# A change to a kernel

A Trainium2 kernel in Tile for eight cores. Each change is traced through the code before it is run; then its result is given, and at the end why.

## The inputs

From the reference program:

~~~python
D_MODEL = 1024
BATCH = 1
SEQ = 2048
DEPTH = 1
CHUNK = 64
MIX_WIDTH = D_MODEL
RWKV_WIDTH = 512
RWKV_HEAD = 64
RWKV_HEADS = RWKV_WIDTH // RWKV_HEAD
DECAY_LORA = 64
AAA_LORA = 64
GATE_LORA = 128
SGU_WIDTH = MIX_WIDTH - RWKV_WIDTH
SGU_GROUPS = 8
SGU_BLOCK = 2 * CHUNK
RWKV_IN = 3 * RWKV_WIDTH + DECAY_LORA + AAA_LORA + GATE_LORA
IN_WIDTH = RWKV_IN + 2 * SGU_WIDTH
MEM_LEN = 256
XA_HEADS = 4
XA_HEAD_DIM = D_MODEL // XA_HEADS
D_FF = ((8 * D_MODEL // 3 + 255) // 256) * 256
RMS_EPS = 1e-6
LN_EPS = 1e-5
LNX_EPS = 64e-5
kernel_name = "hybrid_rwkv7_gmlp_memxattn_block"
~~~

The reference program's inputs, by name, type and shape, before any split over the cores:

~~~text
x: bfloat16 [1, 2048, 1024]
mem: bfloat16 [1, 256, 1024]
norm1_g: bfloat16 [1, 1024]
w_in: bfloat16 [1, 1024, 2816]
shift_mu: bfloat16 [1, 1792]
w0: bfloat16 [1, 512]
w_lora_up: bfloat16 [1, 64, 512]
a0: bfloat16 [1, 512]
a_lora_up: bfloat16 [1, 64, 512]
g_lora_up: bfloat16 [1, 128, 512]
k_k: bfloat16 [1, 512]
k_a: bfloat16 [1, 512]
r_k: bfloat16 [1, 8, 64]
lnx_w: bfloat16 [1, 512]
lnx_b: bfloat16 [1, 512]
sgu_ln_w: bfloat16 [1, 512]
sgu_ln_b: bfloat16 [1, 512]
w_spatial: bfloat16 [1, 8, 128, 128]
b_spatial: bfloat16 [1, 8, 128]
w_out: bfloat16 [1, 1024, 1024]
norm2_g: bfloat16 [1, 1024]
mem_norm_g: bfloat16 [1, 1024]
wq_x: bfloat16 [1, 1024, 1024]
wk_x: bfloat16 [1, 1024, 1024]
wv_x: bfloat16 [1, 1024, 1024]
wo_x: bfloat16 [1, 1024, 1024]
norm3_g: bfloat16 [1, 1024]
w_gate: bfloat16 [1, 1024, 2816]
w_up: bfloat16 [1, 1024, 2816]
w_down: bfloat16 [1, 2816, 1024]
norm_f_g: bfloat16 [1024]
~~~

## The kernel

This version passes the check below. Parts that the changes do not touch are left out, as marked.

~~~python
import ml_dtypes
import numpy as np
from concourse import bass, mybir
from concourse.replica_groups import get_cc_xor_peer_info
AF = mybir.ActivationFunctionType
ALU = mybir.AluOpType
BF, HF, F32 = mybir.dt.bfloat16, mybir.dt.float16, mybir.dt.float32
AX = mybir.AxisListType
GROUPS = [list(range(8))]
ES = 0.6065306597126334
PA = dict(xp=(0, 8), g1=(8, 8), mu=(16, 14), a0=(30, 4), k_k=(34, 4), k_a=(38, 4))
PB = dict(r_k=(0, 4), lnx_w=(4, 4), lnx_b=(8, 4), g2=(12, 8))
def input_shard_spec():
    quad = ("core_a", "core_b")
    return {
        "mem": (None, "hbm", None),
        "wq_x": (None, None, quad),
        "wk_x": (None, None, quad),
        "wv_x": (None, None, quad),
        "wo_x": (None, quad, None),
    }
def _consts():
    p = np.arange(128)
    i128 = np.eye(128)
    same = (p[:, None] // 64 == p[None, :] // 64).astype(np.float64)
# ... lines 26 to 41 left out
def kernel(tc, ins, outs):
# ... lines 43 to 46 left out
    mm = nc.tensor.matmul
    ctx = []
    def enter(c):
        ctx.append(c)
        return c.__enter__()
    ps_pool = enter(tc.psum_pool(name="ps", bufs=6))
    cp = enter(tc.sbuf_pool(name="cp", bufs=1))
    def psum(shape=(128, 512), dt=F32):
        return ps_pool.tile(list(shape), dt, name="ps", tag="ps")
    LOW = 1500
    def psf(shape=(128, 512), dt=F32):
        return ps_pool.tile(list(shape), dt, name="pf", tag="pf", bufs=2)
    def P(shape, dt, name, pool=None, **k):
        return (pool or cp).tile(list(shape), dt, name=name, **k)
    wp = enter(tc.sbuf_pool(name="wp", bufs=2))
    rw = enter(tc.sbuf_pool(name="rw", bufs=1))
    sp = enter(tc.sbuf_pool(name="sp", bufs=1))
    def R(shape, dt, name, **k):
        return rw.tile(list(shape), dt, name=name, **k)
    onesr = R([1, 128], BF, "onesr")
    nc.gpsimd.memset(onesr[:], 1.0)
    E1 = R([128, 4, 4, 66], BF, "E1")
# ... lines 69 to 82 left out
    nc.sync.dma_start(out=xm[:], in_=mtab[bass.ds(pid, 1), :].to_broadcast([128, 1]))
    def load_par(tile_, tab, nm, src, eng):
        o, n = tab[nm]
        eng.dma_start(out=tile_[o:o + n, :], in_=src.rearrange("(c p) -> c p", p=128))
    for nm, src in (("g1", "norm1_g"), ("mu", "shift_mu"), ("a0", "a0"), ("k_k", "k_k"), ("k_a", "k_a")):
# ... lines 88 to 90 left out
    wins = P([128, 8, 1024], BF, "wins", tag="big16")
# ... lines 92 to 101 left out
    I128, BONES, CMAT = cst[:, 0:128], cst[:, 128:256], cst[:, 256:384]
    I2, STRICT, INCL = cst[:, 384:448], cst[:, 448:512], cst[:, 512:576]
    MASKA = cst[:, 448:576]
    LM = [cst[:, 576 + 64 * i:640 + 64 * i] for i in range(6)]
    LMT0 = cst[:, 960:1024]
    IND = cst[:, 1024:1026]
    UBD = cst[:, 1026:1154]
    nhalf = P([128, 16], F32, "nhalf")
    nc.vector.memset(nhalf[:], -0.5)
    ones = P([128, 128], F32, "ones")
    nc.vector.memset(ones[:], 1.0)
    idh = P([128, 128], HF, "idh")
    nc.vector.tensor_copy(idh[:], I128)
    def nosync(later, first):
        tc.add_manual_dep(later.ins, first.ins.name, mybir.DependencyInfo(mybir.DependencyClass.NoSync, mybir.DependencyReason.DATA))
    def rms_rstd(src, n, name, pool, eps=1e-6, after=None):
        junk = pool.tile([128, 1024], BF, name="junk", tag="junk")
        ss = pool.tile([128, 1], F32, name="ss", tag="ss")
        sq = nc.scalar.activation(junk[0:n, :], src, AF.Square, accum_out=ss[0:n, :])
        if after is not None:
            nosync(sq, after)
        ms = pool.tile([128, 1], F32, name="ms", tag="ms")
        nc.vector.tensor_scalar(ms[0:n, :], ss[0:n, :], 1.0 / 1024, eps, ALU.mult, ALU.add)
        rs = pool.tile([128, 1], F32, name=name)
        nc.gpsimd.tensor_tensor(rs[0:n, :], ms[0:n, :], nhalf[0:n, 0:1], op=ALU.pow)
        return rs
    xnT = P([128, 8, 258], HF, "xnT")
    def norm_xn(src, rs, g):
        xn = wp.tile([128, 1024], HF, name="xn", tag="xn")
        for e in range(2):
            sl = slice(e * 512, e * 512 + 512)
            if g is None:
                if e:
                    nc.scalar.activation(xn[:, sl], src[:, sl], AF.Identity, scale=rs[:])
                else:
                    nc.vector.tensor_scalar(xn[:, sl], src[:, sl], rs[:], None, ALU.mult)
            else:
                nc.vector.scalar_tensor_tensor(xn[:, sl], src[:, sl], rs[:], g[:, sl], ALU.mult, ALU.mult)
        return xn
    def norm_T(src, n, rs, g, dst_fn, name, ps_fn=psum):
        xn = norm_xn(src, rs, g)
        tp = ps_fn((128, 8, 128), HF)
        for k in range(8):
            nc.tensor.transpose(tp[:, k, :], xn[:, k * 128:(k + 1) * 128], idh[:])
        dst_fn(tp)
    def put_x(i):
        def f(tp):
            nc.scalar.copy(xnT[:, 0:4, 1 + i * 128:129 + i * 128], tp[:, 0:4, :])
            nc.vector.tensor_copy(xnT[:, 4:8, 1 + i * 128:129 + i * 128], tp[:, 4:8, :])
        return f
    rs1 = [rms_rstd(xt[:, i, :], 128, f"rs1_{i}", wp) for i in range(2)]
    xg = [R([128, 1024], F32, f"xg{i}", tag=("cum" if i else "thw")) for i in range(2)]
    for i in range(2):
        for e in range(2):
            sl = slice(e * 512, e * 512 + 512)
            nc.vector.tensor_tensor(xg[i][:, sl], xt[:, i, sl], gbc[:, sl], op=ALU.mult)
    for i in range(2):
        norm_T(xg[i], 128, rs1[i], None, put_x(i), "xn")
    pps = psum((128, 64), BF)
    nc.tensor.transpose(pps[:, 0:42], parA[:], I128[0:42, 0:42])
    pvA = P([128, 42], F32, "pvA")
    nc.vector.tensor_copy(pvA[:], pps[:, 0:42])
# ... lines 164 to 168 left out
    xms = P([128, 1], F32, "xms")
    nc.vector.tensor_scalar(xms[:], pxs[:, 0:1], 1.0 / 1024, 1e-6, ALU.mult, ALU.add)
    rsp = P([128, 1], F32, "rsp")
    nc.gpsimd.tensor_tensor(rsp[:], xms[:], nhalf[:, 0:1], op=ALU.pow)
    nc.vector.tensor_tensor(rsp[:], rsp[:], xm[:], op=ALU.mult)
    nc.vector.scalar_tensor_tensor(xnT[:, :, 0], pvA[:, 0:8], rsp[:], pvA[:, 8:16], ALU.mult, ALU.mult)
    pvB = P([128, 20], F32, "pvB")
    def prms(nm):
        tab, t = (PA, pvA) if nm in PA else (PB, pvB)
        o, n = tab[nm]
        return t[:, o:o + n]
    def prm(nm, i):
        return prms(nm)[:, i:i + 1]
    omu = P([128, 14], F32, "omu")
    nc.vector.tensor_scalar(omu[:], prms("mu"), -1.0, 1.0, ALU.mult, ALU.add)
# ... lines 184 to 188 left out
    for nm, src in (("lnx_w", "lnx_w"), ("lnx_b", "lnx_b"), ("g2", "norm2_g")):
        load_par(parB, PB, nm, ins[src][0], nc.sync)
    nc.sync.dma_start(out=parB[0:4, :], in_=ins["r_k"][0].rearrange("(c h) n -> c (h n)", h=2))
    memt = R([128, 1024], BF, "memt")
    nc.sync.dma_start(out=memt[:], in_=ins["mem"][0])
    mgb = R([128, 1024], BF, "mgb")
# ... lines 195 to 198 left out
    q64 = lambda p: slice(p * 64, p * 64 + 64)
    def wcol(c, k):
        if 4 <= c < 12:
            return wkv[:, k, (c - 4) * 128:(c - 3) * 128]
        c = c if c < 4 else c - 8
        return wrg[:, k, c * 128:(c + 1) * 128]
    def zchunk(c, dst, filler=False):
        ps = psf() if filler else psum()
        for k in range(8):
            mm(ps[:, 0:257], lhsT=wcol(c, k), rhs=xnT[:, k, 0:257], start=(k == 0), stop=(k == 7))
        tmp = wp.tile([128, 256], F32, name="ztmp", tag="w1f" if filler else "w1")
        nc.scalar.activation(tmp[:], ps[:, 1:257], AF.Identity, scale=omu[:, c:c + 1])
        nc.vector.scalar_tensor_tensor(dst, ps[:, 0:256], prm("mu", c), tmp[:], ALU.mult, ALU.add)
    h12 = R([128, 256], HF, "h12")
    h13 = R([128, 256], HF, "h13")
# ... lines 214 to 217 left out
    E3 = R([128, 4, 4, 64], BF, "E3", tag="E3")
    DT = R([128, 4, 4], F32, "DT")
    kT = R([128, 4, 256], HF, "kT", tag="kT")
    vT = R([128, 4, 256], HF, "vT")
    rT = R([128, 4, 256], HF, "rT")
# ... lines 223 to 225 left out
    AR = R([128, 4, 2, 4, 64], BF, "AR")
# ... lines 227 to 231 left out
    v4 = lambda t: t[:].rearrange("p j (c t) -> p j c t", c=4)
    AB = R([128, 2, 2, 2, 2, 64], BF, "AB")
    RB = R([128, 2, 2, 2, 2, 64], BF, "RB")
    AK = R([128, 2, 2, 2, 2, 64], BF, "AK", tag="cum")
    RK = R([128, 2, 2, 2, 2, 64], BF, "RK")
    M = [R([128, 8, 64], BF, f"M{g}") for g in range(2)]
    MT = [R([128, 8, 64], BF, f"MT{g}", tag=("T1", "T01")[g]) for g in range(2)]
    X = [R([128, 8, 64], BF, f"X{g}") for g in range(2)]
    XT = [R([128, 8, 64], BF, f"XT{g}") for g in range(2)]
    i2b = I2.unsqueeze(1).to_broadcast([128, 8, 64])
    pX = [None, None]
    pXT = [None, None]
    def lmb(m, n=8):
        return m.unsqueeze(1).to_broadcast([128, n, 64])
    zchunk(4, kT[:, 0, :])
    zchunk(5, kT[:, 1, :])
    for tau in range(2):
# ... lines 249 to 261 left out
        for j2 in range(2):
# ... lines 263 to 267 left out
        lastE = nc.scalar.activation(E3[:, js], pcv, AF.Exp, scale=ES)
# ... lines 269 to 273 left out
        for tau in range(2):
# ... lines 275 to 287 left out
        for j2 in range(2):
# ... lines 289 to 296 left out
        for hp in range(2):
# ... lines 298 to 353 left out
    RHS = R([128, 2, 2, 2, 2, 128], BF, "RHS")
    bht = R([128, 2, 4, 128], BF, "bht")
    kht = R([128, 2, 4, 128], BF, "kht")
    vt = R([128, 2, 4, 128], BF, "vt")
    flat = lambda t: t[:].rearrange("p j c t -> p j (c t)")
    for tau in range(2):
# ... lines 360 to 363 left out
        tp = psf((128, 4, 128), BF)
        for j in range(4):
            nc.tensor.transpose(tp[:, j, :], AR[:, j, 0].rearrange("p c t -> p (c t)")[:, tau * 128:(tau + 1) * 128], I128)
        for hp in range(2):
            nc.scalar.copy(RHS[:, :, hp, tau, :, 0:64], tp[:, :, hp * 64:(hp + 1) * 64].rearrange("p (g b) c -> p g b c", g=2))
        tpb = psf((128, 2, 4, 128), BF)
        for j in range(4):
            nc.tensor.transpose(tpb[:, 0, j, :], flat(beh)[:, j, tau * 128:(tau + 1) * 128], I128)
        for j in range(4):
            nc.tensor.transpose(tpb[:, 1, j, :], flat(kth)[:, j, tau * 128:(tau + 1) * 128], I128)
        nc.vector.tensor_copy(bht[:, tau], tpb[:, 0])
        nc.scalar.copy(kht[:, tau], tpb[:, 1])
    for g in range(2):
        pk_ = [psf(), None]
        for hp in range(2):
            f = q64(hp)
            if hp:
                pk_[1] = psf()
            for tau in range(2):
                for j2 in range(2):
                    j = 2 * g + j2
                    o = (tau * 2 + j2) * 64
                    for p in range(2):
                        mm(pk_[hp][q64(p), o:o + 64], lhsT=kt[f, j, tau * 2 + p, :], rhs=AR[f, j, 0, tau * 2 + p, :], start=True, stop=True)
            nc.vector.tensor_tensor(AK[:, g, hp].rearrange("p a b c -> p (a b) c"), pk_[hp][:, 0:256].rearrange("p (u c) -> p u c", u=4), lmb(STRICT, 4), op=ALU.mult)
    for g in range(2):
        pa = psf()
        for u in range(8):
            hp, tau, j2 = u // 4, (u // 2) % 2, u % 2
            for p in range(2):
                mm(pa[q64(p), u * 64:u * 64 + 64], lhsT=AK[q64(p), g, hp, tau, j2, :], rhs=vt[q64(p), tau, 2 * g + j2, q64(hp)], start=True, stop=True)
        nc.scalar.copy(RHS[:, g].rearrange("p h a b c -> p (h a b) c")[:, :, 64:128], pa[:].rearrange("p (u c) -> p u c", u=8))
    pps2 = psf((128, 64), BF)
    nc.tensor.transpose(pps2[:, 0:20], parB[:], I128[0:20, 0:20])
    nc.vector.tensor_copy(pvB[:], pps2[:, 0:20])
    g2s = P([128, 8], F32, "g2s")
    nc.vector.tensor_scalar(g2s[:], prms("g2"), 1.0 / 16.0, None, ALU.mult)
    with tc.high_priority(offset=-LOW):
        wsr = R([128, 8, 128], BF, "wsr", tag="kT")
        nc.sync.dma_start(out=wsr[:], in_=ins["w_spatial"][0].rearrange("g i j -> i g j"))
        bsp = sp.tile([8, 2, 128], BF, name="bsp")
        for i in range(2):
            nc.sync.dma_start(out=bsp[:, i, :], in_=ins["b_spatial"][0])
        lwb = sp.tile([128, 2, 512], BF, name="lwb")
        nc.sync.dma_start(out=lwb[:, 0, :], in_=ins["sgu_ln_w"][0:1, :].to_broadcast([128, 512]))
        nc.sync.dma_start(out=lwb[:, 1, :], in_=ins["sgu_ln_b"][0:1, :].to_broadcast([128, 512]))
        sel = sp.tile([8, 4, 128], BF, name="sel")
        nc.gpsimd.memset(sel[:], 1.0)
        nc.gpsimd.affine_select(out=sel[:].rearrange("g j (a b) -> g j a b", a=2), in_=sel[:].rearrange("g j (a b) -> g j a b", a=2),
                                pattern=[[-2, 4], [-1, 2], [0, 64]], compare_op=ALU.is_equal, fill=0.0, base=0, channel_multiplier=1)
        wsT = R([128, 8, 128], BF, "wsT", tag="kap")
        tw = psf((128, 8, 128), BF)
        for g in range(8):
            nc.tensor.transpose(tw[:, g, :], wsr[:, g, :], I128)
        nc.vector.tensor_copy(wsT[:], tw[:])
        nc.gpsimd.affine_select(out=wsT[:], in_=wsT[:], pattern=[[0, 8], [1, 128]], compare_op=ALU.is_ge, fill=0.0, base=0, channel_multiplier=-1)
        uT = R([128, 4, 256], HF, "uT", tag="tha")
        vn = R([128, 2, 512], HF, "vn")
        gvv = R([128, 2, 512], F32, "gvv", tag="thw")
        for tau in range(2):
            pv2 = psf()
            for k in range(8):
                mm(pv2[:], lhsT=xnT[:, k, 1 + tau * 128:129 + tau * 128], rhs=wins[:, k, 512:1024], start=(k == 0), stop=(k == 7))
            nc.scalar.activation(gvv[:, tau, :], pv2[:], AF.Gelu_apprx_tanh)
        for jj in range(2):
            pu = psf()
            for j2 in range(2):
                j = jj * 2 + j2
                for k in range(8):
                    mm(pu[:, j2 * 256:(j2 + 1) * 256], lhsT=wins[:, k, j * 128:128 + j * 128], rhs=xnT[:, k, 1:257], start=(k == 0), stop=(k == 7))
            nc.scalar.activation(uT[:, 2 * jj:2 * jj + 2, :], pu[:].rearrange("p (a b) -> p a b", a=2), AF.Gelu_apprx_tanh)
        for tau in range(2):
            bst = sp.tile([128, 6], F32, name=f"bst{tau}")
            nc.vector.bn_stats(bst[:], gvv[:, tau, :])
            mv = sp.tile([128, 2], F32, name=f"mv{tau}")
            nc.vector.bn_aggr(mv[:], bst[:])
            ve = sp.tile([128, 1], F32, name=f"ve{tau}")
            nc.vector.tensor_scalar(ve[:], mv[:, 1:2], 1e-5, None, ALU.add)
            rl = sp.tile([128, 1], F32, name=f"rl{tau}")
            nc.gpsimd.tensor_tensor(rl[:], ve[:], nhalf[:, 0:1], op=ALU.pow)
            vc = sp.tile([128, 512], HF, name=f"vc{tau}")
            nc.vector.tensor_scalar(vc[:], gvv[:, tau, :], mv[:, 0:1], rl[:], ALU.subtract, ALU.mult)
            nc.vector.tensor_tensor(vc[:], vc[:], lwb[:, 0, :], op=ALU.mult)
            nc.vector.tensor_tensor(vn[:, tau, :], vc[:], lwb[:, 1, :], op=ALU.add)
        ym = P([128, 8, 256], HF, "ym")
        for j in range(4):
            pmx = psf()
            mm(pmx[:, 0:256], lhsT=sel[:, j, :], rhs=bsp[:].rearrange("g a b -> g (a b)"), start=True, stop=False, skip_group_check=True)
            for tau in range(2):
                for a in range(2):
                    g = 2 * j + a
                    mm(pmx[q64(a), tau * 128:(tau + 1) * 128], lhsT=vn[:, tau, g * 64:(g + 1) * 64], rhs=wsT[:, g, :],
                       start=False, stop=True, skip_group_check=True)
            nc.vector.tensor_tensor(ym[:, 4 + j, :], pmx[:, 0:256], uT[:, j, :], op=ALU.mult)
        wout = P([128, 8, 1024], BF, "wout", tag="big16")
        nc.sync.dma_start(out=wout[:], in_=ins["w_out"][0].rearrange("(k p) n -> p k n", p=128))
    with tc.high_priority(offset=-LOW):
        kvw = P([128, 4, 2048], BF, "kvw", tag="A")
        wk, wv, wq = (kvw[:, i].rearrange("p (k n) -> p k n", k=8) for i in range(3))
        wo = kvw[:, 3].rearrange("p (k n) -> p k n", k=2)
        for d_, nm in ((wk, "wk_x"), (wv, "wv_x"), (wq, "wq_x"), (wo, "wo_x")):
            nc.sync.dma_start(out=d_, in_=ins[nm][0].rearrange("(k p) n -> p k n", p=128))
        gv = R([128, 2048], HF, "gv")
        mT = R([128, 8, 128], HF, "mT", tag="E3")
        def put_m(tp):
            nc.vector.tensor_copy(mT[:], tp[:])
        rsm = rms_rstd(memt[:], 128, "rsm", wp, after=lastE)
        norm_T(memt[:], 128, rsm, mgb, put_m, "mem", psf)
        KT = R([128, 2, 128], HF, "KT")
        VT = R([128, 2, 128], HF, "VT")
        for w_, d_ in ((wk, KT), (wv, VT)):
            pk = psf()
            for d in range(2):
                for k in range(8):
                    mm(pk[:, d * 128:(d + 1) * 128], lhsT=w_[:, k, d * 128:(d + 1) * 128], rhs=mT[:, k, :], start=(k == 0), stop=(k == 7))
            nc.vector.tensor_copy(d_[:], pk[:, 0:256].rearrange("p (a b) -> p a b", a=2))
        wqT = R([128, 2, 1024], BF, "wqT", tag="thw")
        for d in range(2):
            tq = psf((128, 8, 128), BF)
            for k in range(8):
                nc.tensor.transpose(tq[:, k, :], wq[:, k, d * 128:(d + 1) * 128], I128)
            nc.scalar.copy(wqT[:, d, :], tq[:].rearrange("p k c -> p (k c)"))
        for hh in range(2):
            pg = psf()
            for kk in range(4):
                k = hh * 4 + kk
                for d in range(2):
                    mm(pg[:, kk * 128:(kk + 1) * 128], lhsT=wqT[:, d, k * 128:(k + 1) * 128], rhs=KT[:, d, :], start=(d == 0), stop=(d == 1))
            nc.vector.tensor_tensor(gv[:, hh * 512:hh * 512 + 512].rearrange("p (k c) -> p k c", k=4), pg[:].rearrange("p (k c) -> p k c", k=4),
                                    g2s[:, hh * 4:hh * 4 + 4].unsqueeze(2).to_broadcast([128, 4, 128]), op=ALU.mult)
        for e in range(2):
            pv_ = psf()
            for d in range(2):
                mm(pv_[:], lhsT=VT[:, d, :], rhs=wo[:, d, e * 512:(e + 1) * 512], start=(d == 0), stop=(d == 1))
            nc.scalar.copy(gv[:, 1024 + e * 512:1536 + e * 512], pv_[:])
    Z = R([128, 2, 2, 2, 2, 128], BF, "Z")
    for g in range(2):
        for hp in range(2):
            pz = psum()
            for w in range(4):
                for p in range(2):
                    mm(pz[q64(p), w * 128:(w + 1) * 128], lhsT=XT[g][q64(p), hp * 4 + w, :], rhs=RHS[q64(p), g, hp, w // 2, w % 2, :], start=True, stop=True)
            (nc.vector.tensor_copy if hp else nc.scalar.copy)(Z[:, g, hp].rearrange("p a b c -> p (a b) c"), pz[:].rearrange("p (w c) -> p w c", w=4))
    Zu = lambda p, hp, tau, j, a: Z[q64(p), j // 2, hp, tau, j % 2, a * 64:a * 64 + 64]
    RBu = lambda p, hp, tau, j: RB[q64(p), j // 2, hp, tau, j % 2, :]
    ARKu = lambda p, hp, tau, j: RK[q64(p), j // 2, hp, tau, j % 2, :]
    Dg = R([128, 4, 4, 64], BF, "Dg")
    for c in range(4):
        nc.gpsimd.tensor_tensor(Dg[:, c], I2.unsqueeze(1).to_broadcast([128, 4, 64]), DT[:, :, c:c + 1].to_broadcast([128, 4, 64]), op=ALU.mult)
    PT = R([128, 4, 4, 64], BF, "PT", tag="kth")
    T1 = R([128, 4, 128], BF, "T1", tag="T1")
    T01 = R([128, 4, 128], BF, "T01", tag="T01")
    P2 = R([128, 4, 64], BF, "P2")
    Q2 = R([128, 4, 64], BF, "Q2")
    W01 = R([128, 4, 64], BF, "W01")
    W23 = R([128, 4, 64], BF, "W23")
    Q = R([128, 3, 4, 64], F32, "Q")
    jv = lambda ap: ap.rearrange("p (j c) -> p j c", j=4)
    for p in range(2):
        if p == 0:
            pp0 = psum()
            for tau in range(2):
                for j in range(4):
                    for hp in range(2):
                        mm(pp0[q64(hp), (tau * 4 + j) * 64:(tau * 4 + j) * 64 + 64], lhsT=bht[0:64, tau, j, q64(hp)], rhs=Zu(0, hp, tau, j, 0), start=True, stop=True)
            nc.vector.tensor_tensor(T1[:, :, 0:64], jv(pp0[:, 0:256]), Dg[:, 0], op=ALU.add)
            nc.vector.tensor_tensor(P2[:], jv(pp0[:, 256:512]), Dg[:, 2], op=ALU.add)
        ppt = psum()
        for tau in range(2):
# ... lines 533 to 536 left out
        for tau in range(2):
            nc.vector.tensor_tensor(PT[:, tau * 2 + p], jv(ppt[:, tau * 256:(tau + 1) * 256]), Dg[:, tau * 2 + p], op=ALU.add)
        pq = psum()
        for tau in range(2):
# ... lines 541 to 545 left out
        if p == 0:
            nc.scalar.copy(T1[:, :, 64:128], jv(pq[:, 0:256]))
            nc.scalar.copy(Q2[:], jv(pq[:, 256:512]))
        else:
            nc.scalar.copy(Q[:, 0:2].rearrange("p a j c -> p (a j c)"), pq[:])
    pta, ptb, pwb = psum(), psum(), psum()
    for j in range(4):
        for hp in range(2):
            h = q64(hp)
            mm(pwb[h, 256 + j * 64:320 + j * 64], lhsT=P2[h, j, :], rhs=PT[h, 3, j, :], start=True, stop=True)
            mm(pta[h, j * 128:(j + 1) * 128], lhsT=PT[h, 1, j, :], rhs=T1[h, j, :], start=True, stop=True)
            mm(ptb[h, j * 64:(j + 1) * 64], lhsT=PT[h, 3, j, :], rhs=Q2[h, j, :], start=True, stop=True)
            mm(pwb[h, j * 64:(j + 1) * 64], lhsT=T1[h, j, 0:64], rhs=PT[h, 1, j, :], start=True, stop=True)
    ptv = jv(pta[:])
    nc.scalar.copy(W23[:], jv(pwb[:, 256:512]))
    nc.vector.tensor_tensor(T01[:, :, 64:128], ptv[:, :, 64:128], Q[:, 0], op=ALU.add)
    nc.scalar.copy(T01[:, :, 0:64], ptv[:, :, 0:64])
    nc.vector.tensor_tensor(Q[:, 2], jv(ptb[:, 0:256]), Q[:, 1], op=ALU.add)
    nc.scalar.copy(W01[:], jv(pwb[:, 0:256]))
    send = R([128, 4, 128], BF, "send")
    pse = psum()
    for j in range(4):
        for hp in range(2):
            h = q64(hp)
            mm(pse[h, j * 128:j * 128 + 64], lhsT=T01[h, j, 0:64], rhs=W23[h, j, :], start=True, stop=True)
            mm(pse[h, j * 128 + 64:j * 128 + 128], lhsT=W23[h, j, :], rhs=T01[h, j, 64:128], start=True, stop=True)
    psv = jv(pse[:])
    nc.scalar.copy(send[:, :, 0:64], psv[:, :, 0:64])
    nc.vector.tensor_tensor(send[:, :, 64:128], psv[:, :, 64:128], Q[:, 2], op=ALU.add)
    Sall = R([128, 8, 4, 64], BF, "Sall", tag="Sall")
    nc.gpsimd.memset(Sall[:, 0], 0.0)
    st_all = R([128, 8, 4, 128], BF, "st_all", tag="st_all")
    with tc.collective(replica_groups=GROUPS, shared_outs=[st_all[:]], sems=1, stream="st") as cc:
        (recv,) = cc.sems
        inc = cc.remote_dma_broadcast_einops(st_all[:].rearrange("p r j c -> p r (j c)"), send[:].rearrange("p j c -> p (j c)"),
                                             remote_sem=recv, repeat="R p f -> S p R f")
        st_trig = cc.triggers[-1]
        cc.wait_inc(recv, inc, acquire=[st_all[:]])
    for j in range(4):
        zchunk(j, rT[:, j, :], True)
        nc.vector.tensor_tensor(AR[:, j, 1], v4(rT)[:, j], E1[:, j, :, 1:65], op=ALU.mult)
    zchunk(13, h13[:], True)
    for src, dst in ((be, RB), (kt, RK)):
        for g in range(2):
            for hp in range(2):
                f = q64(hp)
                prb = psf()
                for tau in range(2):
                    for j2 in range(2):
                        j = 2 * g + j2
                        o = (tau * 2 + j2) * 64
                        for p in range(2):
                            mm(prb[q64(p), o:o + 64], lhsT=src[f, j, tau * 2 + p, :], rhs=AR[f, j, 1, tau * 2 + p, :], start=True, stop=True)
                nc.vector.tensor_tensor(dst[:, g, hp].rearrange("p a b c -> p (a b) c"), prb[:, 0:256].rearrange("p (u c) -> p u c", u=4), lmb(INCL, 4), op=ALU.mult)
    R2 = R([128, 4, 4, 64], BF, "R2")
    pY = [psum(), psum()]
    for p in range(2):
        pr = psum()
        for tau in range(2):
            for j in range(4):
                o = (tau * 4 + j) * 64
                for hp in range(2):
                    mm(pr[q64(hp), o:o + 64], lhsT=Zu(p, hp, tau, j, 0), rhs=RBu(p, hp, tau, j), start=True, stop=True)
        for tau in range(2):
            c = tau * 2 + p
            nc.vector.tensor_tensor(R2[:, :, c, :], pr[:, tau * 256:(tau + 1) * 256].rearrange("p (j c) -> p j c", j=4), AR[:, :, 1, c, :], op=ALU.add)
        for tau in range(2):
            for j in range(4):
                o = (tau * 4 + j) * 64
                for hp in range(2):
                    mm(pY[p][q64(hp), o:o + 64], lhsT=Zu(p, hp, tau, j, 1), rhs=RBu(p, hp, tau, j),
                       start=(tau == 0 and j == 0), stop=False, skip_group_check=True)
                    mm(pY[p][q64(hp), o:o + 64], lhsT=vt[q64(p), tau, j, q64(hp)], rhs=ARKu(p, hp, tau, j),
                       start=False, stop=False, skip_group_check=True)
    nc.scalar.activation(h13[:], h13[:], AF.Tanh, scale=0.5)
    nc.vector.tensor_scalar(h13[:], h13[:], 0.5, 0.5, ALU.mult, ALU.add)
    brk = sp.tile([128, 4, 128], BF, name="brk")
    nc.gpsimd.tensor_tensor(brk[:], BONES.unsqueeze(1).to_broadcast([128, 4, 128]), prms("r_k").unsqueeze(2).to_broadcast([128, 4, 128]), op=ALU.mult)
    gT = R([128, 4, 256], HF, "gT")
    for jj in range(2):
        psg = psf()
        for j2 in range(2):
            j = jj * 2 + j2
            mm(psg[:, j2 * 256:(j2 + 1) * 256], lhsT=glora[:, j * 128:(j + 1) * 128], rhs=h13[:], start=True, stop=True)
        nc.scalar.copy(gT[:, 2 * jj:2 * jj + 2, :], psg[:, :].rearrange("p (a b) -> p a b", a=2))
    nc.gpsimd.tensor_tensor(k2[:], rT[:], k2[:], op=ALU.mult)
    gw = R([128, 4, 256], BF, "gw")
    gb = R([128, 4, 256], BF, "gb")
    for j in range(4):
        pb = psf()
        mm(pb[:, 0:256], lhsT=brk[:, j, :], rhs=k2[:, j, :], start=True, stop=True)
        bo = wp.tile([128, 256], F32, name="bo", tag="w1f")
        nc.vector.tensor_tensor(bo[:], pb[:, 0:256], vT[:, j, :], op=ALU.mult)
        nc.vector.scalar_tensor_tensor(gb[:, j, :], bo[:], prm("lnx_b", j), gT[:, j, :], ALU.add, ALU.mult)
        nc.vector.tensor_scalar(gw[:, j, :], gT[:, j, :], prm("lnx_w", j), None, ALU.mult)
    ev = P([128, 8, 1024], HF, "ev", tag="A")
    evv = P([128, 8, 1024], HF, "evv", tag="B")
    for buf, src, st in ((ev, gv[:, 0:1024], "gG"), (evv, gv[:, 1024:2048], "gV")):
        with tc.collective(replica_groups=GROUPS, shared_outs=[buf[:]], sems=1, stream=st) as cc:
            inc = cc.remote_dma_broadcast_einops(buf[:], src, remote_sem=cc.sems[0], repeat="R p f -> S p R f")
            nosync(cc.triggers[-1], st_trig)
            cc.wait_inc(cc.sems[0], inc, acquire=[buf[:]])
    hi = tc.high_priority(offset=2500)
    hi.__enter__()
    nc.vector.tensor_copy(Sall[:, 1], st_all[:, 0, :, 64:128])
    for q in range(1, 7):
        pf = psum()
        for j in range(4):
            for hp in range(2):
                mm(pf[q64(hp), j * 64:j * 64 + 64], lhsT=st_all[q64(hp), q, j, 0:64], rhs=Sall[q64(hp), q, j, :], start=True, stop=True)
        nc.vector.tensor_tensor(Sall[:, q + 1], pf[:, 0:256].rearrange("p (j c) -> p j c", j=4), st_all[:, q, :, 64:128], op=ALU.add)
    pidv = nc.vector.partition_id()
    Sc = [R([128, 4, 64], BF, f"Sc{c}") for c in range(4)]
    nc.vector.tensor_copy(Sc[0][:].unsqueeze(1), Sall[:, bass.ds(pidv, 1), :, :])
    for c, w_, b_, q_ in ((1, PT[:, 0], 0, T1[:, :, 64:128]), (2, W01[:], 0, T01[:, :, 64:128]), (3, PT[:, 2], 2, Q2[:])):
        pf = psum()
        for j in range(4):
            for hp in range(2):
                mm(pf[q64(hp), j * 64:j * 64 + 64], lhsT=w_[q64(hp), j, :], rhs=Sc[b_][q64(hp), j, :], start=True, stop=True)
        nc.vector.tensor_tensor(Sc[c][:], jv(pf[:, 0:256]), q_, op=ALU.add)
    hi.__exit__(None, None, None)
    po = [[psf(), psf()], [psum(), psum()]]
    with tc.high_priority(offset=-LOW):
        for i in range(2):
            for e in range(2):
                for kk in (4, 5, 6, 7):
                    mm(po[i][e][:], lhsT=ym[:, kk, i * 128:(i + 1) * 128], rhs=wout[:, kk, e * 512:(e + 1) * 512], start=(kk == 4), stop=False)
    hi = tc.high_priority(offset=200)
    hi.__enter__()
    epsx = P([128, 1], F32, "epsx")
    nc.vector.memset(epsx[:], 64e-5)
# ... lines 677 to 679 left out
    for tau in range(2):
        for p in range(2):
            c = tau * 2 + p
            for j in range(4):
                o = (tau * 4 + j) * 64
                for hp in range(2):
                    mm(pY[p][q64(hp), o:o + 64], lhsT=Sc[c][q64(hp), j, :], rhs=R2[q64(hp), j, c, :], start=False, stop=True, skip_group_check=True)
            pyv = pY[p][:, tau * 256:(tau + 1) * 256].rearrange("p (j t) -> p j t", j=4)
            nc.scalar.activation(y2[:, :, tau, p, :], pyv, AF.Square)
            nc.vector.tensor_tensor(yg[:, :, tau, p, :], pyv, gw5[:, tau, p], op=ALU.mult)
# ... lines 690 to 692 left out
        vr = wp.tile([128, 8], F32, name="vr", tag="vr")
        nc.scalar.activation(vr[:], pvr[:, 0:8], AF.Sqrt, scale=1.0 / 64, bias=epsx[:])
        nc.vector.reciprocal(vr[:], vr[:])
        vhl = wp.tile([128, 2, 8], BF, name="vhl", tag="vhl")
        nc.vector.tensor_copy(vhl[:, 0, :], vr[:])
        nc.vector.tensor_tensor(vhl[:, 1, :], vr[:], vhl[:, 0, :], op=ALU.subtract)
        pbr = psum()
        for j in range(4):
            for hp in range(2):
                for w in range(2):
                    mm(pbr[q64(hp), j * 128:(j + 1) * 128], lhsT=vhl[:, w, 2 * j + hp:2 * j + hp + 1].to_broadcast([128, 64]), rhs=I128, start=(w == 0), stop=(w == 1))
        ygv = yg[:, :, tau].rearrange("p j a b -> p j (a b)")
        nc.vector.tensor_tensor(ygv, ygv, pbr[:].rearrange("p (j t) -> p j t", j=4), op=ALU.mult)
# ... lines 706 to 715 left out
    NF = 22
# ... lines 717 to 719 left out
    def load_gu(i):
        wg.append(fp.tile([128, 8, 256], BF, name=f"wg{i}", tag="wg", bufs=5))
        wu.append(fp.tile([128, 8, 256], BF, name=f"wu{i}", tag="wu", bufs=5))
        nc.sync.dma_start(out=wg[i][:], in_=wgv[:, :, i * 256:(i + 1) * 256])
        nc.sync.dma_start(out=wu[i][:], in_=wuv[:, :, i * 256:(i + 1) * 256])
# ... lines 725 to 731 left out
    hT = [fp.tile([128, 8, 128], HF, name=f"hT{i}", tag=f"h{i}") for i in range(2)]
    def put_h(i):
        def f(tp):
            nc.vector.tensor_copy(hT[i][:, 0:4, :], tp[:, 0:4, :])
            nc.scalar.copy(hT[i][:, 4:8, :], tp[:, 4:8, :])
        return f
    def rms_halves(i, name):
        junk = wp.tile([128, 1024], BF, name="junk", tag="junk")
        ss = wp.tile([128, 2], F32, name="ss2", tag="ss2")
        for e in range(2):
            nc.scalar.activation(junk[:, e * 512:e * 512 + 512], x2[:, i, e * 512:e * 512 + 512], AF.Square, accum_out=ss[:, e:e + 1])
        ms = wp.tile([128, 1], F32, name="ms2", tag="ms2")
        nc.vector.tensor_scalar(ms[:], ss[:, 0:1], ss[:, 1:2], 1.0 / 1024, ALU.add, ALU.mult)
        nc.vector.tensor_scalar(ms[:], ms[:], 1e-6, None, ALU.add)
        rs = wp.tile([128, 1], F32, name=name)
        nc.gpsimd.tensor_tensor(rs[:], ms[:], nhalf[:, 0:1], op=ALU.pow)
        return rs
# ... lines 749 to 755 left out
        rs = rms_halves(i, f"rs2_{i}")
        norm_T(x2[:, i, :], 128, rs, None, put_h(i), "h2")
    pT = [fp.tile([128, 8, 128], HF, name=f"pT{i}", tag=f"fin{i}") for i in range(2)]
    pes, nms, sms = [], [], []
    pss = [[None, None], [None, None]]
    for i in range(2):
        pes.append(wp.tile([128, 4, 256], HF, name="pe", tag="w2a"))
        nms.append(wp.tile([128, 4], F32, name="nm", tag="nm"))
        sms.append(wp.tile([128, 4], F32, name="sm", tag="sm"))
        for hh in range(2):
# ... lines 766 to 770 left out
    for i in range(2):
        pe, nm, sm = pes[i], nms[i], sms[i]
        rsx = wp.tile([128, 4], F32, name="rsx", tag="rsx")
        tp = psf((128, 8, 128), HF)
        for hh in range(2):
# ... lines 776 to 794 left out
    hT3 = P([128, 8, 256], HF, "hT3", fp)
    def put_h3(i):
        def f(tp):
            nc.vector.tensor_copy(hT3[:, 0:4, i * 128:(i + 1) * 128], tp[:, 0:4, :])
            nc.scalar.copy(hT3[:, 4:8, i * 128:(i + 1) * 128], tp[:, 4:8, :])
        return f
# ... lines 801 to 803 left out
    EARLY = 4
    pgus = {}
    def gate_up(f, pgu, c0, n):
        o = (f % 2) * 128
        for w_, b0 in ((wg, 0), (wu, 256)):
            for k in range(8):
                mm(pgu[:, b0 + c0:b0 + c0 + n], lhsT=w_[f // 2][:, k, o:o + 128], rhs=hT3[:, k, c0:c0 + n], start=(k == 0), stop=(k == 7))
# ... lines 811 to 813 left out
    for f in range(NF):
# ... lines 815 to 820 left out
        sg = wp.tile([128, 256], F32, name="sg", tag="w1")
# ... lines 822 to 827 left out
    fin = [fp.tile([128, 1024], BF, name=f"fin{i}", tag=f"fin{i}") for i in range(2)]
# ... lines 829 to 855 left out
~~~

## The check

Each version is built for the chip and then run in the instruction-level simulator with its race detector on. The run must end, and the outputs must be finite and agree with the reference within bounds. A version can fail by a data race, a semaphore race, a deadlock, NaN or inf, wrong values, a read of memory that it has not written, or a refusal by the build. The simulator fills memory that was never written with NaN and refuses most reads of bytes that still belong to an earlier tile. Tile gives a tile its slot at its first write; tiles of one tag take their slots in the order in which the code first writes them, while other ready work may be reordered; a deadlock over slots is found when the kernel is built.

## Change 1, to the kernel above

~~~diff
--- before.py
+++ after.py
@@ -138,11 +138,13 @@
             else:
                 nc.vector.scalar_tensor_tensor(xn[:, sl], src[:, sl], rs[:], g[:, sl], ALU.mult, ALU.mult)
         return xn
-    def norm_T(src, n, rs, g, dst_fn, name, ps_fn=psum):
+    def norm_T(src, n, rs, g, dst_fn, name, ps_fn=psum, behind=None):
         xn = norm_xn(src, rs, g)
         tp = ps_fn((128, 8, 128), HF)
         for k in range(8):
-            nc.tensor.transpose(tp[:, k, :], xn[:, k * 128:(k + 1) * 128], idh[:])
+            t = nc.tensor.transpose(tp[:, k, :], xn[:, k * 128:(k + 1) * 128], idh[:])
+            if behind is not None:
+                nosync(t, behind)
         dst_fn(tp)
     def put_x(i):
         def f(tp):
@@ -399,6 +401,11 @@
     g2s = P([128, 8], F32, "g2s")
     nc.vector.tensor_scalar(g2s[:], prms("g2"), 1.0 / 16.0, None, ALU.mult)
     with tc.high_priority(offset=-LOW):
+        for j in range(4):
+            zchunk(j, rT[:, j, :], True)
+            nc.vector.tensor_tensor(AR[:, j, 1], v4(rT)[:, j], E1[:, j, :, 1:65], op=ALU.mult)
+        zchunk(13, h13[:], True)
+    with tc.high_priority(offset=-LOW):
         wsr = R([128, 8, 128], BF, "wsr", tag="kT")
         nc.sync.dma_start(out=wsr[:], in_=ins["w_spatial"][0].rearrange("g i j -> i g j"))
         bsp = sp.tile([8, 2, 128], BF, name="bsp")
@@ -425,77 +432,6 @@
             for k in range(8):
                 mm(pv2[:], lhsT=xnT[:, k, 1 + tau * 128:129 + tau * 128], rhs=wins[:, k, 512:1024], start=(k == 0), stop=(k == 7))
             nc.scalar.activation(gvv[:, tau, :], pv2[:], AF.Gelu_apprx_tanh)
-        for jj in range(2):
-            pu = psf()
-            for j2 in range(2):
-                j = jj * 2 + j2
-                for k in range(8):
-                    mm(pu[:, j2 * 256:(j2 + 1) * 256], lhsT=wins[:, k, j * 128:128 + j * 128], rhs=xnT[:, k, 1:257], start=(k == 0), stop=(k == 7))
-            nc.scalar.activation(uT[:, 2 * jj:2 * jj + 2, :], pu[:].rearrange("p (a b) -> p a b", a=2), AF.Gelu_apprx_tanh)
-        for tau in range(2):
-            bst = sp.tile([128, 6], F32, name=f"bst{tau}")
-            nc.vector.bn_stats(bst[:], gvv[:, tau, :])
-            mv = sp.tile([128, 2], F32, name=f"mv{tau}")
-            nc.vector.bn_aggr(mv[:], bst[:])
-            ve = sp.tile([128, 1], F32, name=f"ve{tau}")
-            nc.vector.tensor_scalar(ve[:], mv[:, 1:2], 1e-5, None, ALU.add)
-            rl = sp.tile([128, 1], F32, name=f"rl{tau}")
-            nc.gpsimd.tensor_tensor(rl[:], ve[:], nhalf[:, 0:1], op=ALU.pow)
-            vc = sp.tile([128, 512], HF, name=f"vc{tau}")
-            nc.vector.tensor_scalar(vc[:], gvv[:, tau, :], mv[:, 0:1], rl[:], ALU.subtract, ALU.mult)
-            nc.vector.tensor_tensor(vc[:], vc[:], lwb[:, 0, :], op=ALU.mult)
-            nc.vector.tensor_tensor(vn[:, tau, :], vc[:], lwb[:, 1, :], op=ALU.add)
-        ym = P([128, 8, 256], HF, "ym")
-        for j in range(4):
-            pmx = psf()
-            mm(pmx[:, 0:256], lhsT=sel[:, j, :], rhs=bsp[:].rearrange("g a b -> g (a b)"), start=True, stop=False, skip_group_check=True)
-            for tau in range(2):
-                for a in range(2):
-                    g = 2 * j + a
-                    mm(pmx[q64(a), tau * 128:(tau + 1) * 128], lhsT=vn[:, tau, g * 64:(g + 1) * 64], rhs=wsT[:, g, :],
-                       start=False, stop=True, skip_group_check=True)
-            nc.vector.tensor_tensor(ym[:, 4 + j, :], pmx[:, 0:256], uT[:, j, :], op=ALU.mult)
-        wout = P([128, 8, 1024], BF, "wout", tag="big16")
-        nc.sync.dma_start(out=wout[:], in_=ins["w_out"][0].rearrange("(k p) n -> p k n", p=128))
-    with tc.high_priority(offset=-LOW):
-        kvw = P([128, 4, 2048], BF, "kvw", tag="A")
-        wk, wv, wq = (kvw[:, i].rearrange("p (k n) -> p k n", k=8) for i in range(3))
-        wo = kvw[:, 3].rearrange("p (k n) -> p k n", k=2)
-        for d_, nm in ((wk, "wk_x"), (wv, "wv_x"), (wq, "wq_x"), (wo, "wo_x")):
-            nc.sync.dma_start(out=d_, in_=ins[nm][0].rearrange("(k p) n -> p k n", p=128))
-        gv = R([128, 2048], HF, "gv")
-        mT = R([128, 8, 128], HF, "mT", tag="E3")
-        def put_m(tp):
-            nc.vector.tensor_copy(mT[:], tp[:])
-        rsm = rms_rstd(memt[:], 128, "rsm", wp, after=lastE)
-        norm_T(memt[:], 128, rsm, mgb, put_m, "mem", psf)
-        KT = R([128, 2, 128], HF, "KT")
-        VT = R([128, 2, 128], HF, "VT")
-        for w_, d_ in ((wk, KT), (wv, VT)):
-            pk = psf()
-            for d in range(2):
-                for k in range(8):
-                    mm(pk[:, d * 128:(d + 1) * 128], lhsT=w_[:, k, d * 128:(d + 1) * 128], rhs=mT[:, k, :], start=(k == 0), stop=(k == 7))
-            nc.vector.tensor_copy(d_[:], pk[:, 0:256].rearrange("p (a b) -> p a b", a=2))
-        wqT = R([128, 2, 1024], BF, "wqT", tag="thw")
-        for d in range(2):
-            tq = psf((128, 8, 128), BF)
-            for k in range(8):
-                nc.tensor.transpose(tq[:, k, :], wq[:, k, d * 128:(d + 1) * 128], I128)
-            nc.scalar.copy(wqT[:, d, :], tq[:].rearrange("p k c -> p (k c)"))
-        for hh in range(2):
-            pg = psf()
-            for kk in range(4):
-                k = hh * 4 + kk
-                for d in range(2):
-                    mm(pg[:, kk * 128:(kk + 1) * 128], lhsT=wqT[:, d, k * 128:(k + 1) * 128], rhs=KT[:, d, :], start=(d == 0), stop=(d == 1))
-            nc.vector.tensor_tensor(gv[:, hh * 512:hh * 512 + 512].rearrange("p (k c) -> p k c", k=4), pg[:].rearrange("p (k c) -> p k c", k=4),
-                                    g2s[:, hh * 4:hh * 4 + 4].unsqueeze(2).to_broadcast([128, 4, 128]), op=ALU.mult)
-        for e in range(2):
-            pv_ = psf()
-            for d in range(2):
-                mm(pv_[:], lhsT=VT[:, d, :], rhs=wo[:, d, e * 512:(e + 1) * 512], start=(d == 0), stop=(d == 1))
-            nc.scalar.copy(gv[:, 1024 + e * 512:1536 + e * 512], pv_[:])
     Z = R([128, 2, 2, 2, 2, 128], BF, "Z")
     for g in range(2):
         for hp in range(2):
@@ -581,10 +517,27 @@
                                              remote_sem=recv, repeat="R p f -> S p R f")
         st_trig = cc.triggers[-1]
         cc.wait_inc(recv, inc, acquire=[st_all[:]])
-    for j in range(4):
-        zchunk(j, rT[:, j, :], True)
-        nc.vector.tensor_tensor(AR[:, j, 1], v4(rT)[:, j], E1[:, j, :, 1:65], op=ALU.mult)
-    zchunk(13, h13[:], True)
+    hi = tc.high_priority(offset=2500)
+    hi.__enter__()
+    nc.vector.tensor_copy(Sall[:, 1], st_all[:, 0, :, 64:128])
+    fms = []
+    for q in range(1, 7):
+        pf = psum()
+        for j in range(4):
+            for hp in range(2):
+                fm = mm(pf[q64(hp), j * 64:j * 64 + 64], lhsT=st_all[q64(hp), q, j, 0:64], rhs=Sall[q64(hp), q, j, :], start=True, stop=True)
+        fms.append(fm)
+        nc.vector.tensor_tensor(Sall[:, q + 1], pf[:, 0:256].rearrange("p (j c) -> p j c", j=4), st_all[:, q, :, 64:128], op=ALU.add)
+    pidv = nc.vector.partition_id()
+    Sc = [R([128, 4, 64], BF, f"Sc{c}") for c in range(4)]
+    nc.vector.tensor_copy(Sc[0][:].unsqueeze(1), Sall[:, bass.ds(pidv, 1), :, :])
+    for c, w_, b_, q_ in ((1, PT[:, 0], 0, T1[:, :, 64:128]), (2, W01[:], 0, T01[:, :, 64:128]), (3, PT[:, 2], 2, Q2[:])):
+        pf = psum()
+        for j in range(4):
+            for hp in range(2):
+                mm(pf[q64(hp), j * 64:j * 64 + 64], lhsT=w_[q64(hp), j, :], rhs=Sc[b_][q64(hp), j, :], start=True, stop=True)
+        nc.vector.tensor_tensor(Sc[c][:], jv(pf[:, 0:256]), q_, op=ALU.add)
+    hi.__exit__(None, None, None)
     for src, dst in ((be, RB), (kt, RK)):
         for g in range(2):
             for hp in range(2):
@@ -617,6 +570,41 @@
                        start=(tau == 0 and j == 0), stop=False, skip_group_check=True)
                     mm(pY[p][q64(hp), o:o + 64], lhsT=vt[q64(p), tau, j, q64(hp)], rhs=ARKu(p, hp, tau, j),
                        start=False, stop=False, skip_group_check=True)
+    with tc.high_priority(offset=-LOW):
+        for jj in range(2):
+            pu = psf()
+            for j2 in range(2):
+                j = jj * 2 + j2
+                for k in range(8):
+                    um = mm(pu[:, j2 * 256:(j2 + 1) * 256], lhsT=wins[:, k, j * 128:128 + j * 128], rhs=xnT[:, k, 1:257], start=(k == 0), stop=(k == 7))
+                    if k == 0:
+                        nosync(um, fms[0])
+            nc.scalar.activation(uT[:, 2 * jj:2 * jj + 2, :], pu[:].rearrange("p (a b) -> p a b", a=2), AF.Gelu_apprx_tanh)
+        for tau in range(2):
+            bst = sp.tile([128, 6], F32, name=f"bst{tau}")
+            nc.vector.bn_stats(bst[:], gvv[:, tau, :])
+            mv = sp.tile([128, 2], F32, name=f"mv{tau}")
+            nc.vector.bn_aggr(mv[:], bst[:])
+            ve = sp.tile([128, 1], F32, name=f"ve{tau}")
+            nc.vector.tensor_scalar(ve[:], mv[:, 1:2], 1e-5, None, ALU.add)
+            rl = sp.tile([128, 1], F32, name=f"rl{tau}")
+            nc.gpsimd.tensor_tensor(rl[:], ve[:], nhalf[:, 0:1], op=ALU.pow)
+            vc = sp.tile([128, 512], HF, name=f"vc{tau}")
+            nc.vector.tensor_scalar(vc[:], gvv[:, tau, :], mv[:, 0:1], rl[:], ALU.subtract, ALU.mult)
+            nc.vector.tensor_tensor(vc[:], vc[:], lwb[:, 0, :], op=ALU.mult)
+            nc.vector.tensor_tensor(vn[:, tau, :], vc[:], lwb[:, 1, :], op=ALU.add)
+        ym = P([128, 8, 256], HF, "ym")
+        for j in range(4):
+            pmx = psf()
+            mm(pmx[:, 0:256], lhsT=sel[:, j, :], rhs=bsp[:].rearrange("g a b -> g (a b)"), start=True, stop=False, skip_group_check=True)
+            for tau in range(2):
+                for a in range(2):
+                    g = 2 * j + a
+                    mm(pmx[q64(a), tau * 128:(tau + 1) * 128], lhsT=vn[:, tau, g * 64:(g + 1) * 64], rhs=wsT[:, g, :],
+                       start=False, stop=True, skip_group_check=True)
+            nc.vector.tensor_tensor(ym[:, 4 + j, :], pmx[:, 0:256], uT[:, j, :], op=ALU.mult)
+        wout = P([128, 8, 1024], BF, "wout", tag="big16")
+        nc.sync.dma_start(out=wout[:], in_=ins["w_out"][0].rearrange("(k p) n -> p k n", p=128))
     nc.scalar.activation(h13[:], h13[:], AF.Tanh, scale=0.5)
     nc.vector.tensor_scalar(h13[:], h13[:], 0.5, 0.5, ALU.mult, ALU.add)
     brk = sp.tile([128, 4, 128], BF, name="brk")
@@ -638,6 +626,45 @@
         nc.vector.tensor_tensor(bo[:], pb[:, 0:256], vT[:, j, :], op=ALU.mult)
         nc.vector.scalar_tensor_tensor(gb[:, j, :], bo[:], prm("lnx_b", j), gT[:, j, :], ALU.add, ALU.mult)
         nc.vector.tensor_scalar(gw[:, j, :], gT[:, j, :], prm("lnx_w", j), None, ALU.mult)
+    with tc.high_priority(offset=-LOW):
+        kvw = P([128, 4, 2048], BF, "kvw", tag="A")
+        wk, wv, wq = (kvw[:, i].rearrange("p (k n) -> p k n", k=8) for i in range(3))
+        wo = kvw[:, 3].rearrange("p (k n) -> p k n", k=2)
+        for d_, nm in ((wk, "wk_x"), (wv, "wv_x"), (wq, "wq_x"), (wo, "wo_x")):
+            nc.sync.dma_start(out=d_, in_=ins[nm][0].rearrange("(k p) n -> p k n", p=128))
+        gv = R([128, 2048], HF, "gv")
+        mT = R([128, 8, 128], HF, "mT", tag="E3")
+        def put_m(tp):
+            nc.vector.tensor_copy(mT[:], tp[:])
+        rsm = rms_rstd(memt[:], 128, "rsm", wp, after=lastE)
+        norm_T(memt[:], 128, rsm, mgb, put_m, "mem", psf, behind=fms[-1])
+        KT = R([128, 2, 128], HF, "KT")
+        VT = R([128, 2, 128], HF, "VT")
+        for w_, d_ in ((wk, KT), (wv, VT)):
+            pk = psf()
+            for d in range(2):
+                for k in range(8):
+                    mm(pk[:, d * 128:(d + 1) * 128], lhsT=w_[:, k, d * 128:(d + 1) * 128], rhs=mT[:, k, :], start=(k == 0), stop=(k == 7))
+            nc.vector.tensor_copy(d_[:], pk[:, 0:256].rearrange("p (a b) -> p a b", a=2))
+        wqT = R([128, 2, 1024], BF, "wqT", tag="thw")
+        for d in range(2):
+            tq = psf((128, 8, 128), BF)
+            for k in range(8):
+                nc.tensor.transpose(tq[:, k, :], wq[:, k, d * 128:(d + 1) * 128], I128)
+            nc.scalar.copy(wqT[:, d, :], tq[:].rearrange("p k c -> p (k c)"))
+        for hh in range(2):
+            pg = psf()
+            for kk in range(4):
+                k = hh * 4 + kk
+                for d in range(2):
+                    mm(pg[:, kk * 128:(kk + 1) * 128], lhsT=wqT[:, d, k * 128:(k + 1) * 128], rhs=KT[:, d, :], start=(d == 0), stop=(d == 1))
+            nc.vector.tensor_tensor(gv[:, hh * 512:hh * 512 + 512].rearrange("p (k c) -> p k c", k=4), pg[:].rearrange("p (k c) -> p k c", k=4),
+                                    g2s[:, hh * 4:hh * 4 + 4].unsqueeze(2).to_broadcast([128, 4, 128]), op=ALU.mult)
+        for e in range(2):
+            pv_ = psf()
+            for d in range(2):
+                mm(pv_[:], lhsT=VT[:, d, :], rhs=wo[:, d, e * 512:(e + 1) * 512], start=(d == 0), stop=(d == 1))
+            nc.scalar.copy(gv[:, 1024 + e * 512:1536 + e * 512], pv_[:])
     ev = P([128, 8, 1024], HF, "ev", tag="A")
     evv = P([128, 8, 1024], HF, "evv", tag="B")
     for buf, src, st in ((ev, gv[:, 0:1024], "gG"), (evv, gv[:, 1024:2048], "gV")):
@@ -645,25 +672,6 @@
             inc = cc.remote_dma_broadcast_einops(buf[:], src, remote_sem=cc.sems[0], repeat="R p f -> S p R f")
             nosync(cc.triggers[-1], st_trig)
             cc.wait_inc(cc.sems[0], inc, acquire=[buf[:]])
-    hi = tc.high_priority(offset=2500)
-    hi.__enter__()
-    nc.vector.tensor_copy(Sall[:, 1], st_all[:, 0, :, 64:128])
-    for q in range(1, 7):
-        pf = psum()
-        for j in range(4):
-            for hp in range(2):
-                mm(pf[q64(hp), j * 64:j * 64 + 64], lhsT=st_all[q64(hp), q, j, 0:64], rhs=Sall[q64(hp), q, j, :], start=True, stop=True)
-        nc.vector.tensor_tensor(Sall[:, q + 1], pf[:, 0:256].rearrange("p (j c) -> p j c", j=4), st_all[:, q, :, 64:128], op=ALU.add)
-    pidv = nc.vector.partition_id()
-    Sc = [R([128, 4, 64], BF, f"Sc{c}") for c in range(4)]
-    nc.vector.tensor_copy(Sc[0][:].unsqueeze(1), Sall[:, bass.ds(pidv, 1), :, :])
-    for c, w_, b_, q_ in ((1, PT[:, 0], 0, T1[:, :, 64:128]), (2, W01[:], 0, T01[:, :, 64:128]), (3, PT[:, 2], 2, Q2[:])):
-        pf = psum()
-        for j in range(4):
-            for hp in range(2):
-                mm(pf[q64(hp), j * 64:j * 64 + 64], lhsT=w_[q64(hp), j, :], rhs=Sc[b_][q64(hp), j, :], start=True, stop=True)
-        nc.vector.tensor_tensor(Sc[c][:], jv(pf[:, 0:256]), q_, op=ALU.add)
-    hi.__exit__(None, None, None)
     po = [[psf(), psf()], [psum(), psum()]]
     with tc.high_priority(offset=-LOW):
         for i in range(2):
~~~

### Trace

1. The diff, in order.
   - `norm_T` gains `behind=None`; when it is set, each PE transpose gets a NoSync edge.
   - `zchunk(0..3)`, the `AR[:, j, 1]` products and `zchunk(13)` move up ahead of `wsr` at low priority (tags `pf`, `w1f`; `rT`, `AR`, `h13`).
   - The `pu`, `bn_stats`, `vc`, `ym`, `wout` block and the `kvw` to `gv` block leave their places (tags `pf`, `tha`, `big16`, `A`, `E3`, `thw`).
   - The scan over `st_all`, `Sall`, `Sc` moves to just after the `st` collective (tag `ps`), collecting `fms`.
   - The `pu` to `wout` block returns after the `pY` matmuls, with `nosync(um, fms[0])`.
   - The `kvw` to `gv` block returns after `gw`/`gb`, with `behind=fms[-1]`.
   - The scan's old place is emptied.

2. New names. `fm` is the last matmul of each trip q=1..6, so `fms` has six entries: `fms[0]` is q=1, j=3, hp=1, and `fms[-1]` is q=6. Both are bound before `um` and `norm_T(..., behind=fms[-1])` use them. `nosync` reads `.ins` of its two arguments, here matmul and transpose results. The printed code uses `.ins` on an activation result and a trigger; what a matmul call returns is not printed. This is a small residual risk. The two earlier `norm_T` calls and the `h2` call pass no `behind`.

3. Are the inputs of the early `zchunk` written? `wcol(c)` for c<4 and for 13 (mapped to 5) reads `wrg`; its load is in left-out lines, but the definition of `wcol` stands before, and `zchunk` calls for other chunks already follow it. `xnT` columns 0 to 256 are written by `put_x` and the `xnT[:, :, 0]` line. `omu` and `prm("mu", c)` come from `pvA`, long before. `E1[:, j, :, 1:65]` is produced in left-out lines before the RHS section. `rT`, `h13` and `AR` exist by then. The transposes into RHS read `AR[:, j, 0]`, while the new writes go to `AR[:, j, 1]`. Every tile is tracked, so this closes.

4. Does a moved tile change the order within its tag?
   - `kT` to `wsr`: unchanged.
   - `tha`: `uT` stays the next printed tile of it; only its first write is later.
   - `thw`: `gvv` is written in the `pv2` loop, read by `bn_stats` in the later block, and `wqT` comes after that. The release of `gvv` depends on work ahead of `wqT`.
   - `big16`: `wins` is last read by `pu`, then `wout` follows.
   - `A`: `kvw` is still written before `ev`, and its readers end ahead of the last of the `gv` copies.
   - `E3`: `mT` follows the readers of `E3`.
   No pair is swapped.

5. Tag `pf`, two slots. The new order is five zchunk tiles, `tw`, two `pv2`, eight `prb`, two `pu`, four `pmx`, two `psg`, four `pb`, then mem `tp`, two `pk`, two `tq`, two `pg`, two `pv_`, then `po[0]`. Does any of these hold a slot while needing a later one? The zchunk tile ends with its two readers; `prb` needs `AR`, `be`, `kt` and ends with one multiply. `pu` ends at the Gelu; `pmx` needs `uT` and `vn`, both from earlier tiles. `pb` needs `k2` and `vT`; the `gb` and `gw` lines after it need `gT` from `psg`. Mem `tp` ends at `put_m`. `po[0]` stays open past the last `pY` work, and the gather sources `gv` are complete before it. No tile holds back its own release.

6. Can `nosync(um, fms[0])` close a cycle? `um` must be issued after `fms[0]`. `fms[0]` needs `st_all`, `Sall[:, 1]` and a `ps` slot. `st_all` comes from `send` on every core; `send` comes from `T01`, `W23`, `Q`, which come from `Z`, `bht`, `PT`, `Dg`. None reads `uT`, `ym` or a `pf` tile later than those of step 5 that stand before the edge. In the printed chain from `Z` to the scan only `psum()` appears. `st_all` and `Sall` have tags of their own whose earlier users, if any, would be in left-out lines above. No edge runs back.

7. Can `behind=fms[-1]` close one? `fms[-1]` needs the five preceding scan steps. Those use `pf = psum()` tiles (tag `ps`), each freed by the following `Sall[:, q + 1]` add. Nothing there uses `mT`, `gv`, `ev` or `evv`. The edge closes forward. The first `tp` write is also after `pb` by tag order, and `pb` needs `rT`, `k2`, `vT`, all independent of mem.

8. Tag `ps`, six slots. Before, `pY` and `pr` came ahead of the scan; now nine scan tiles come ahead of `pY[0]`, `pY[1]`, `pr`, `pr`. Each scan tile is released by one vector add. Does `pY` then wait for something that needs `pY`? `Sc` no longer does; `pr` needs `Z` and `RB`. Afterwards `pY` twice and `po[1]` twice hold four, leaving two for the later `pvr` and `pbr` tiles (`pvr` is allocated in a left-out line). The steady picture is the one with the scan finished, so no slot is short.

9. Scan reads. `Sall[:, 0]` is a Pool memset and `Sall[:, 1]` a vector copy; trip q=1 reads slot 1 and writes 2, q=3 reads 3 and writes 4, q=6 reads 6 and writes 7. `Sall[:, bass.ds(pidv, 1)]` may touch 0 to 7, all written. `T1`, `T01`, `Q2`, `W01`, `PT` are complete before `send`. `cc.wait_inc(recv, inc, acquire=[st_all[:]])` precedes the first read of `st_all` in code, so the data has landed.

10. Collectives. `gG` and `gV` still come after `st`, with `nosync(cc.triggers[-1], st_trig)`. Each has its own semaphore and stream, so no increment is shared. `ev` in tag `A` is reached after `kvw` is released on each core, and `shared_outs` covers the buffer. `wq` reads end before the `gv` writes feeding the `gG` send, and `wo` reads before the last `gv` copy feeding the `gV` send. All cores run one schedule.

11. PSUM bits. `pY` starts with `start=(tau == 0 and j == 0)` per half; hp=0 writes partitions 0-63 and hp=1 64-127, disjoint quadrants, and the Trainium skill's PSUM page makes the clear cover only the quadrants written. The later `Sc` matmuls use `start=False` on the same tile. `pmx` keeps its selector matmul first over all 128 partitions. Order within each tile is unchanged, since accumulation into one tile is tracked.

12. Other shared buffers. `w1f`: five `ztmp` then four `bo`, same order. `xn` and `junk`: mem remains between the two input norms and the `h2` norms. `h13` is written earlier and rewritten by Tanh later. `k2 = rT * k2` stays after. Tags and shapes are unchanged, so the static pools do not grow.

13. Weighing. No suspicion followed to a failure. The riskiest new access is the ordered `pu` matmul behind `fms[0]`, holding up later `pf` tiles; it closes because the scan uses only `psum()` slots and inputs that need no `uT`, `ym` or later `pf` tile. The residue is unseen tag users and `.ins` on matmul results. The forecast is that the version builds, ends and agrees with the reference.

Verdict before the run: it passes the check (chance of passing: 86 in 100).

### Result

The version failed with a data race.

~~~text
concourse.bass_interp.WorkerRaceCondition: Worker process crashed during simulation: 1 (exit code 1), 2 (exit code 1), 3 (exit code 1), 4 (exit code 1), 5 (exit code 1), 6 (exit code 1), 7 (exit code 1), 8 (exit code 1)
Worker 1 raised bass_rust.PsumBankConflict: PSUM bank conflict (core 0): PE WRITE(ps_1772) and the earlier PE WRITE(ps_1772) both use PSUM bank 5, partitions 64-95, and nothing orders them: the earlier instruction is PE instruction #2499 and engine PE is only synchronized with PE instructions through #2435. PSUM collision: two Tensor Engine matmuls from different row tiles (stationary operands at SBUF partitions 0 and 64, tiling mode 64x64) write the same PSUM bank quadrant (partitions 64-127 and 64-127) without ordering. The PE array runs different row tiles of one tiling mode concurrently; o [cut]
Prior Instruction I-1824 :  PE Matmult out=[dt.float32@ps_1772_set+33216:[[512, 64], [1, 64]]] in=[dt.bfloat16@RK_269_set+960:[[1024, 64], [1, 64]], dt.bfloat16@vt_1105_set+960:[[1024, 64], [1, 64]]] start_tensor_calc=False stop_tensor_calc=False tile_size=(64, 64) tile_position=(0, 64) ldweights=False  layer=timed_kernel
Current Instruction I-2158 :  PE Matmult out=[dt.float32@ps_1772_set+32768:[[512, 64], [1, 64]]] in=[dt.bfloat16@R2_1771_set+65536:[[1024, 64], [1, 64]], dt.bfloat16@Sc0_1656_set+16384:[[256, 64], [1, 64]]] start_tensor_calc=False stop_tensor_calc=True tile_size=(64, 64) tile_position=(64, 64) ldweights=False  layer=timed_kernel
Prior Instruction Traceback:
File "kernel.py", line 571, in kernel
mm(pY[p][q64(hp), o:o + 64], lhsT=vt[q64(p), tau, j, q64(hp)], rhs=ARKu(p, hp, tau, j),
~~~

## Trying a fix

The prior write is the p=0 matmul of `vt` with `ARKu`: offset 33216-32768=448 is tau=1, j=3, hp=1, with operands at partition 0. The current one is the `Sc[0]` matmul for hp=1, with operands at partition 64. Both write partitions 64-127 of `pY[0]` from different row tiles, so queue order is not enough. Before the change the scan, code placed after the `pY` matmuls, made `Sc` wait on Vector work behind later PE work. Moving the scan up removed that. PE is synchronized through #2435 and the prior write is #2499: the `R2` wait ends at `pr`, ahead of `pY`. One repair is to supply a completion chain. Issuing each `pr` behind its `pY[p]` matmuls makes the existing `R2` wait cover them, for p=1 too, and leaves the early scan alone. The message is cut after "concurrently; o".

~~~diff
--- before.py
+++ after.py
@@ -554,4 +554,13 @@
     pY = [psum(), psum()]
     for p in range(2):
+        ys = []
+        for tau in range(2):
+            for j in range(4):
+                o = (tau * 4 + j) * 64
+                for hp in range(2):
+                    ys.append(mm(pY[p][q64(hp), o:o + 64], lhsT=Zu(p, hp, tau, j, 1), rhs=RBu(p, hp, tau, j),
+                                 start=(tau == 0 and j == 0), stop=False, skip_group_check=True))
+                    ys.append(mm(pY[p][q64(hp), o:o + 64], lhsT=vt[q64(p), tau, j, q64(hp)], rhs=ARKu(p, hp, tau, j),
+                                 start=False, stop=False, skip_group_check=True))
         pr = psum()
         for tau in range(2):
@@ -559,16 +568,11 @@
                 o = (tau * 4 + j) * 64
                 for hp in range(2):
-                    mm(pr[q64(hp), o:o + 64], lhsT=Zu(p, hp, tau, j, 0), rhs=RBu(p, hp, tau, j), start=True, stop=True)
+                    r = mm(pr[q64(hp), o:o + 64], lhsT=Zu(p, hp, tau, j, 0), rhs=RBu(p, hp, tau, j), start=True, stop=True)
+                    for y in ys:
+                        nosync(r, y)
+                    ys = [r]
         for tau in range(2):
             c = tau * 2 + p
             nc.vector.tensor_tensor(R2[:, :, c, :], pr[:, tau * 256:(tau + 1) * 256].rearrange("p (j c) -> p j c", j=4), AR[:, :, 1, c, :], op=ALU.add)
-        for tau in range(2):
-            for j in range(4):
-                o = (tau * 4 + j) * 64
-                for hp in range(2):
-                    mm(pY[p][q64(hp), o:o + 64], lhsT=Zu(p, hp, tau, j, 1), rhs=RBu(p, hp, tau, j),
-                       start=(tau == 0 and j == 0), stop=False, skip_group_check=True)
-                    mm(pY[p][q64(hp), o:o + 64], lhsT=vt[q64(p), tau, j, q64(hp)], rhs=ARKu(p, hp, tau, j),
-                       start=False, stop=False, skip_group_check=True)
     with tc.high_priority(offset=-LOW):
         for jj in range(2):
~~~

Every `pr` matmul is issued after all 32 `pY[p]` matmuls. `R2` waits for `pr`, and the `Sc` matmuls wait for `R2`, so both earlier row tiles have completed. The values and `ps` tile count stay the same, and `pY` needs nothing from `pr`, so no cycle arises. The risks are a detector that does not carry completion through the queue, and a further fault that this early stop hid, in the moved blocks or the collectives. Both look modest. Chance of passing: 82 in 100.

The patched version passed the check.

The pass shows that the reported conflict is gone and that the check finds no second fault behind it; the patched version was not run on a chip. The patch cures the fault: the existing `R2` wait now stands for finished `pY[p]` writes. It gives up issuing `pr` before the `RK` products are ready, and chains the `pr` matmuls among themselves, an extra order that no run tested alone. The early scan stays.

## Why change 1 failed

The message's rule decides: row tiles of one tiling mode run concurrently, so PE program order is insufficient between writes to one bank quadrant. In the passing kernel the scan stood after `pY`. Likely its matmuls were issued later on PE, and vector adds waiting for them covered the earlier `pY` writes. That schedule is not printed.

A chip is exposed too: the Trainium skill's PSUM page gives `PSUM_COLLISION`, error 1004, as measured for such writes at four or more fp32 columns; these have 64. Whether these two overlap there is not run.

The trace in hindsight. Step 11 went wrong: "Order within each tile is unchanged, since accumulation into one tile is tracked." It checked `has_written` clearing by output quadrant and assumed that tracking orders two PE writes. It never compared the contraction partitions. `vt[q64(p), ...]` and `Zu(p, ...)` use rows chosen by p, while `Sc[c][q64(hp), j, :]` uses rows chosen by hp, both into `pY[p][q64(hp), ...]`. At p=0, hp=1 that is row tile 0 against 64; at p=1, hp=0 it is 64 against 0. The PSUM page leaves the order of such writes to software.

Step 8 noted that nine scan tiles now precede `pY`, but asked only about slots. Asking which wait now separates the `Sc` matmuls from the earlier `pY` writes would have shown that neither `Sc[0]` nor `R2` covers the `pY[0]` matmuls. The patched version makes `R2` cover them.

Step 9's conclusion that the data has landed rests on `acquire=[st_all[:]]` making the reads wait; `cc.wait_inc` itself executes nothing here. Step 9 also calls `W01` and all of `PT` complete before `send`, but `W01`, `PT[:, 0]` and `PT[:, 2]` do not feed `send`. Their `Sc` readers are safe because Tile makes those reads wait for the writes.

To carry over. When a change alters the order or the waits around matmuls into one PSUM bank, compare the stationary operands' start partitions for all matmuls into each bank quadrant. If row tiles of one tiling mode differ, name the wait on completion that still separates them; PE program order does not.
